# A change to a kernel

A Trainium2 kernel in raw Bass. Each change is traced through the code before it is run; then its result is given, and at the end why.

## The inputs

From the reference program:

~~~python
D_MODEL = 2048
BATCH = 1
SEQ = 256
DEPTH = 2
HEAD_DIM = 128
N_HEADS = D_MODEL // HEAD_DIM
A_Q_HEADS = N_HEADS // 2
A_KV_HEADS = A_Q_HEADS // 4
A_HALF_WINDOW = 128
B_HEADS = N_HEADS - A_Q_HEADS
B_CONFIGS = ((128, 1), (512, 4), (2048, 16))
C_HEADS = N_HEADS
GRID_W = 64
NA_KH = 8
NA_KW = 16
RMS_EPS = 1e-5
NEG = -1e30
A_Q_COLS = A_Q_HEADS * HEAD_DIM
A_KV_COLS = A_KV_HEADS * HEAD_DIM
B_COLS = B_HEADS * HEAD_DIM
AB_WIDTH = A_Q_COLS + B_COLS
AB_SPLITS = (A_Q_COLS,
             A_Q_COLS + A_KV_COLS,
             A_Q_COLS + 2 * A_KV_COLS,
             A_Q_COLS + 2 * A_KV_COLS + B_COLS,
             A_Q_COLS + 2 * A_KV_COLS + 2 * B_COLS,
             A_Q_COLS + 2 * A_KV_COLS + 3 * B_COLS)
AB_IN_COLS = A_Q_COLS + 2 * A_KV_COLS + 3 * B_COLS + AB_WIDTH
C_WIDTH = C_HEADS * HEAD_DIM
C_IN_COLS = 4 * C_WIDTH
DEPTH_2 = 1
POOL_WINDOWS = (2, 4, 8, 16)
POOL_GROUPS = 4
POOL_GROUP_DIM = D_MODEL // 16
GDN_HEAD_DIM = 128
GDN_CONV = 4
def setup_inputs(seed=0):
    out = dict(first_inputs(seed))
    for name, value in second_inputs(seed + 1).items():
        if name != "x":
            out[name + "_2"] = value
    return out
def setup_inputs(seed=0):
    import zlib
    import numpy as np
    out = dict(_drawn_inputs(seed))
    spreads = {}
    factors = {'ln_ab': 7.675,
     'sink_a': 4.877,
     'ln_c': 8.0,
     'rpb_c': 4.262,
     'norm1_w_2': 3.823,
     'pool_b_2': 64.0,
     'gdn_norm_w_2': 23.605,
     'lru_conv_b_2': 10.573,
     'lru_ba_2': 200.0,
     'lru_bx_2': 198.16,
     'norm2_w_2': 12.386,
     'final_norm_w_2': 22.687,
     'pool_scale_2': 7.782}
    for name, (base, spread) in spreads.items():
        noise = np.random.default_rng([zlib.crc32(name.encode()), seed]).standard_normal(out[name].shape)
        drawn = base * np.exp(spread * noise) if base else spread * noise
        out[name] = __import__('jax').numpy.asarray(drawn.astype(out[name].dtype))
    for name, factor in factors.items():
        out[name] = (out[name] * factor).astype(out[name].dtype)
    return out
~~~

## The kernel

This version passes the check below. Parts that the changes do not touch are left out, as marked.

~~~python
from contextlib import ExitStack
import concourse.bass as bass
from concourse import mybir
F32, FR = mybir.dt.float32, mybir.dt.float32r
ALU, ACT, AX_X = mybir.AluOpType, mybir.ActivationFunctionType, mybir.AxisListType.X
P = 128
S = 256
D = 2048
NT = S // P
NK = D // P
PANEL = 512
QK = 4
# ... lines 13 to 48 left out
U0, Q0, K0, V0, Z0, XR0, GR0, CONV0, SPARE0 = 0, 4, 10, 16, 22, 28, 34, 40, 58
SQ0 = CONV0 + 6
# ... lines 51 to 71 left out
def program(nc, a):
    ctx = ExitStack()
    with ctx:
# ... lines 75 to 85 left out
        ident = sb("ident", [P, P])
# ... lines 87 to 95 left out
        with nc.sbuf_tensor("proj", [P, 64, S], F32) as proj:
# ... lines 97 to 101 left out
        aux = ctx.enter_context(nc.psum_tensor("aux", [P, 4, PANEL], F32))
# ... lines 103 to 133 left out
        lru_pre, lru_sig, lru_ab, lru_m2, lru_mult, lru_gelu, lru_y = (
            sem(n) for n in ("lru_pre", "lru_sig", "lru_ab", "lru_m2", "lru_mult", "lru_gelu", "lru_y"))
# ... lines 136 to 142 left out
        decay_in, decay_cum, decay_arg, decay_exp, gram_ready, gram_masked = (
            sem(n) for n in ("decay_in", "decay_cum", "decay_arg", "decay_exp", "gram_ready", "gram_masked"))
        pack_masked, packed_rows, rows_spread, pool_split = (
            sem(n) for n in ("pack_masked", "packed_rows", "rows_spread", "pool_split"))
        level_masked, x_init, x_turned, x_copied, x_next, w1_ready, w1_out, z_ready_inv = (
            sem(n) for n in ("level_masked", "x_init", "x_turned", "x_copied",
                             "x_next", "w1_ready", "w1_out", "z_ready_inv"))
        x_back_mm, x_back, x_even = sem("x_back_mm"), sem("x_back"), sem("x_even")
# ... lines 151 to 173 left out
        window = lambda t: slice(t * KEYS_AT, t * KEYS_AT + KEYS)
        keys_of = lambda layer, t: window(t) if layer else slice(0, S)
# ... lines 176 to 189 left out
        xt = proj[:, 48:64, :]
        lnf = proj[:, 48:56, :].rearrange("p a s -> p (a s)")
        final_gain = work[:, 16:24, :].rearrange("p a s -> p (a s)")
        by_token = lambda v: v.rearrange("p (t a) s -> p t (a s)", t=NT)
        x_f = by_token(proj[:, 0:16, :])
        late = lambda m: ff_x[:, 4 * m:4 * m + 4, :, :].rearrange("p k a s -> p k (a s)")
        LAST = slice((N_OUT - 1) * PANEL, N_OUT * PANEL)
        LEFT, PIECES = slice(0, 768), (slice(768, 1408), slice(1408, D))
        scaled_tokens = lambda n: token_scale[:].unsqueeze(1).broadcast_to([P, n, S])
# ... lines 199 to 202 left out
        turned_v = lambda layer, n: layer == 0 and n == 0
        token_v = lambda layer, n: proj[:, value_tile(layer, n), :].rearrange("p (k d) -> p k d", k=NT)
        halves = lambda h: acc[:, h, :].rearrange("p (j a s) -> p j a s", j=2, a=2)
        tiles = lambda first, n: proj[:, first:first + n, :]
        blocks = lambda first, n: proj[:, first:first + n // 2, :].rearrange("p a (b s) -> p (a b) s", b=2)
        wblocks = lambda first, n: work[:, first:first + n // 2, :].rearrange("p a (b s) -> p (a b) s", b=2)
        consts = wblocks(20, 16)
        const = lambda i: consts[:, i, :]
        lru_w = wblocks(6, 12)
        counts = work[:, 12:16, :]
        pool_a, pool_b = work[:, 16:20, :], work[:, 0:3, :]
        gate_w = small[:, 64:256].rearrange("p (k n) -> p k n", k=NK)
        flat_proj = proj[:].rearrange("p a s -> p (a s)")
        first_gain = flat_proj[:, 48 * S - NK:48 * S]
        gw = ff_x[:, 0, :, :].rearrange("p a s -> p (a s)")[:, 0:24 * NK].rearrange("p (k n) -> p k n", k=NK)
        gw_hi, gw_lo = gw[:, :, 0:12], gw[:, :, 12:24]
        gates_t, fold_gates = work[0:24, 5, :], apart[0:24, APART - 16:APART - 4]
        inv_norm = lambda x: small[:, 8 + 8 * x:16 + 8 * x]
        eps = small[:, 62:63]
        by_head_tile = lambda v: v.rearrange("p (h t) -> p t h", t=NT)
        inv_q, inv_k = small[:, 8:20], by_head_tile(small[:, 20:32])
        go_norm, inv_q2 = small[:, 64:76], small[:, 76:88]
        decay_rows = lambda h: wblocks(26 + h % 2, 2)
        a_log, dt_bias, exp_a_log, c_neg, c_pos = (small[:, 32 + 6 * i:38 + 6 * i] for i in range(5))
        by_tile = lambda v: v.rearrange("p (t h) -> p t h", t=NT)
        g_x, g_u, g_w, g_eq, g_q, g_rc = (gates[:, 18 * i:18 * i + 18] for i in range(6))
        g_log, g_beta, g_cum, g_ncum = (by_tile(gates[:, 108 + 12 * i:120 + 12 * i]) for i in range(4))
        g_rest, g_nbeta = gates[:, 18:24], by_tile(gates[:, 36:48])
        g_beta1, g_beta2 = by_tile(gates[:, 54:66]), by_tile(gates[:, 66:78])
        bV = blocks(SPARE0, 12)
# ... lines 233 to 244 stand in the diff
        odd = lambda v, r: blocks_of(v, r)[:, :, :, 1, :]
        packed = lambda v, r: v.rearrange("p m (n b) -> p m n b", b=2 << r)
        x_bank = lambda g: (acc_bank(3), aux[:, 2, :], aux[:, 3, :])[g]
        by_row = lambda i: apart[:, 12 * BASE * i:12 * BASE * (i + 1)].rearrange("p (m j) -> p m j", m=12)
        b_rows, x_rows_inv, x_less = by_row(0), by_row(1), by_row(2)
        place = const(M_PLACE)[:, 0:BASE]
        select = squared[:].rearrange("p t n -> p (t n)").rearrange("p (k n) -> p k n", n=P)
        spread = lambda k: (aux[:, 0, 12 * BASE * (BASE - 1 - k):12 * BASE * (BASE - k)] if k >= BASE - 2 else
                            aux[:, 1, 12 * BASE * (BASE - 3 - k):12 * BASE * (BASE - 2 - k)]).rearrange(
            "p (m j) -> p m j", m=12)
        v_bank = lambda g: (aux[:, 2, :], aux[:, 3, :], acc_bank(2))[g]
        def row_of(vector, n):
            return bass.AP(tensor=vector.tensor, offset=0, ap=[[0, P], [1, n]])
        block = ctx.enter_context(nc.Block())
        def paired(eng, n, body, straight=1):
            for i in range(straight):
                body(i, i % 2)
            pairs = (n - straight) // 2
            if pairs:
                with eng.Fori(0, pairs) as r:
                    body(2 * r + straight, straight % 2)
                    body(2 * r + (straight + 1), straight % 2 ^ 1)
            if n % 2 == 0:
                body(n - 1, 1)
        @block.sync
        def _(sp):
            def load(gp, dst, src, chunks=range(4)):
                for c in chunks:
                    sp.wait_ge(lo_ready, 4 * gp - 3 + c)
                    sp.dma_start(dst(c), src(c)).then_inc(raw_landed[c], 16)
# ... lines 275 to 286 left out
            def load_x(i):
                cols = slice(i * PANEL, (i + 1) * PANEL)
                sp.dma_start(resid[:, :, cols], x_rows[:, :, cols]).then_inc(x_landed[i], 16)
# ... lines 290 to 321 left out
            sp.dma_start(ident[:], a["ident"]).then_inc(ident_landed, 16)
# ... lines 323 to 365 left out
            for half in range(2):
                load(AT_OUT2 + half, lambda c: raw[:, c], lambda c: out2_piece(*OUT2_PIECES[4 * half + c]))
# ... lines 368 to 370 left out
            with sp.Fori(0, FFN_GROUPS) as g:
                gp = g * N_FFN + AT_FFN
                for half in range(2):
                    with sp.Fori(0, 4) as q:
                        load_up(gp + q + 4 * half, up, g * D + q * PANEL + half * FFN_GROUPS * D)
# ... lines 376 to 383 left out
        def _(act):
            chain = Chain(act, act_chain)
            copy = lambda out, in_, **k: nc.scalar.activation(out, in_, ACT.Copy, **k)
            def split(gp, c, first=False):
# ... lines 388 to 390 left out
                copy(w_hi[:, c % 2], raw[:, c]).then_inc(hi_ready, 1)
            def low_to(gp, h, out, flip):
                act.wait_ge(w_used, 4 * gp + (2 * h + 2))
                copy(out, halves(h ^ flip)[:, :, 1, :]).then_inc(low_copied, 1)
# ... lines 395 to 418 left out
            def tile_pair(tile):
                return lambda h: proj[:, tile + 2 * h:tile + 2 * h + 2, :]
# ... lines 421 to 461 left out
            def high_of_x(k, i, gain, x_hi):
                act.wait_ge(turned, 4 * k + i - 3)
                for j in range(4):
# ... lines 465 to 468 left out
                    ins = copy(out, x, scale=params[:, gain + kb:gain + kb + 1])
# ... lines 470 to 497 left out
            def turn_out(layer, n, b):
# ... lines 499 to 502 left out
                if layer == 0:
                    copy(PT(b), aux[:, 3, :].rearrange("p (k s) -> p k s", k=NT)).then_inc(probs_out, 1)
                else:
                    copy(windows(flat_work, 8 + 2 * b), windows(flat_aux, 6)).then_inc(probs_out, 1)
# ... lines 507 to 514 left out
            def silu(j):
                z = proj[:, Z_TILE + 4 * j:Z_TILE + 4 * j + 4, :]
                nc.scalar.activation(z, z, ACT.Silu).then_inc(z_ready, 1)
            def high(layer, j):
                act.wait_ge(gated, 4 * layer + j + 1)
                out, y = ff_hi[:, 4 * j:4 * j + 4, :], proj[:, 4 * j:4 * j + 4, :]
                if layer == 1:
                    out, y = in_rows(out), from_columns(y)
                copy(out, y).then_inc(y_hi, 1)
# ... lines 524 to 540 left out
            def mixers(p, c):
                f = nc.scalar.activation
                bank = aux[:, 0, 2 * P:2 * P + 24].rearrange("p (t n) -> p t n", t=NT)
                if (p, c) == (0, 0):
                    act.wait_ge(mid_landed, 16 * 8)
                    copy(gw_hi, gate_w).then_inc(gw_high, 1)
                if (p, c) == (0, 3):
                    act.wait_ge(gates_mm, 1)
                    copy(gates_t, aux[0:24, 0, 0:S]).then_inc(gates_out, 1)
# ... lines 550 to 560 left out
                if 0 <= b < LRU_B:
                    act.wait_ge(lru_pre, b + 1)
                    pre = aux[:, 1 + b % 2, :]
                    f(proj[:, CONV0 + b, :], pre[:, 0:S], ACT.Sigmoid, bias=params[:, PR_BA + b:PR_BA + b + 1])
                    f(proj[:, CONV0 + 6 + b, :], pre[:, S:2 * S], ACT.Sigmoid,
                      bias=params[:, PR_BX + b:PR_BX + b + 1]).then_inc(lru_sig, 1)
                if (p, c) == (4, 0):
                    act.wait_ge(lru_sig, LRU_B)
                    act.wait_ge(gates_ready, 1)
                    for b in range(LRU_B):
                        f(proj[:, CONV0 + 12 + b, :], proj[:, CONV0 + b, :], ACT.Exp, scale=c_neg[:, b:b + 1])
                if (p, c) == (4, 1):
                    act.wait_ge(pool_mm, 1)
                    for b in range(LRU_B):
                        ins = f(work[:, b, :], proj[:, CONV0 + b, :], ACT.Tanh, scale=c_pos[:, b:b + 1])
# ... lines 576 to 583 left out
                for n in (2, 3) if at == 22 else (at - 20,) if 20 <= at < 38 and at != 23 else ():
                    if c == 0:
                        act.wait_ge(evacuated, 2 * (AT_IN2 + p))
                    copy(proj[:, CONV0 + n, :], proj[:, Q0 + n, :],
                         scale=params[:, PR_GDN_CONV + 54 + n:PR_GDN_CONV + 54 + n + 1]).then_inc(conv_begun, 1)
                if at in (23, 28, 32, 36):
                    x = (23, 28, 32, 36).index(at)
                    q = tiles(CONV0 + 4 * x, 4)
# ... lines 592 to 598 left out
                if 6 <= p < 9 and c == 3:
                    act.wait_ge(ss_eps, p - 5)
                    f(inv_norm(p - 6), inv_norm(p - 6), ACT.Sqrt).then_inc(ss_root, 1)
                if p >= 7 and c == 1:
                    act.wait_ge(decay_arg, p - 6)
                    for h in (2 * (p - 7), 2 * (p - 7) + 1):
                        D_ = gram(h)
                        f(D_[:, 0, :], D_[:, 0, :], ACT.Exp, bias=g_ncum[:, 0, h:h + 1])
                        f(D_[:, 1, :], aux[:, 0, (h % 2) * S + P:(h % 2) * S + S], ACT.Exp, bias=g_rest[:, h:h + 1])
                        f(D_[:, 2, :], D_[:, 2, :], ACT.Exp, bias=g_ncum[:, 1, h:h + 1])
                        for t in range(NT):
                            ins = f(gB[:, 2 * h + t, :], gB[:, 2 * h + t, :], ACT.Exp, bias=g_cum[:, t, h:h + 1])
                    ins.then_inc(decay_exp, 1)
            def middle():
                f = nc.scalar.activation
                bank4 = lambda v: v.rearrange("p (a b) -> p a b", a=4)
                act.wait_ge(conv_done, LRU_B + 18)
                f(tiles(CONV0 + 16, 2), tiles(CONV0 + 16, 2), ACT.Silu).then_inc(silu_done, 1)
                act.wait_ge(pool_y, 1)
                act.wait_ge(lru_y, 1)
                copy(act_hi[:, 0:POOL_G, :], tiles(U0, POOL_G)).then_inc(mid_hi, 1)
                copy(act_hi[:, POOL_G + GDN_H:NK, :], tiles(XR0, LRU_B)).then_inc(mid_hi, 1)
                def turned_inverse(g):
                    act.wait_ge(x_turned, g + 1)
                    copy(gXT[:, 4 * g:4 * g + 4, :], bank4(x_bank(g))).then_inc(x_copied, 1)
                def beta_values(g):
                    act.wait_ge(gv_turned, g + 1)
                    act.wait_ge(beta_ready, 1)
                    for m in range(4 * g, 4 * g + 4):
                        ins = copy(bV[:, m, :], v_bank(g)[:, (m % 4) * P:(m % 4 + 1) * P],
                                   scale=g_beta1[:, m % 2, m // 2:m // 2 + 1])
# ... lines 630 to 642 stand in the diff
                beta_values(2)
                act.wait_ge(evacuated, 2 * AT_OUT2)
                f(tiles(Z0, GDN_H), tiles(Z0, GDN_H), ACT.Silu).then_inc(silu_done, 1)
                turned_inverse(0)
                turned_inverse(1)
                for r in range(FIRST_ROUND, 5):
                    even_columns(r, 0)
                    if r == FIRST_ROUND:
                        turned_inverse(2)
                    even_columns(r, 1)
                    packed_product(r, 0)
                    even_columns(r, 2)
                    packed_product(r, 1)
                    packed_product(r, 2)
                for g in range(3):
                    act.wait_ge(w1_ready, 3 * (5 - FIRST_ROUND) + g + 1)
                    copy(gW1[upper, 4 * g:4 * g + 4, lower], bank4(aux[:, g, :])[upper, :, lower]).then_inc(w1_out, 1)
                split(AT_OUT2, 3)
                for j in range(3):
                    act.wait_ge(go_ready, j + 1)
                    f(tiles(SQ0 + 2 * j, 2), aux[:, j, :].rearrange("p (a s) -> p a s", a=2), ACT.Square
                      ).then_inc(go_sq, 1)
                act.wait_ge(go_eps, 1)
                f(go_norm, go_norm, ACT.Sqrt, bias=eps).then_inc(go_root, 1)
                split(AT_OUT2 + 1, 0)
                for j in range(3):
                    act.wait_ge(go_y, j + 1)
                    copy(act_hi[:, POOL_G + 2 * j:POOL_G + 2 * j + 2, :], tiles(K0 + 2 * j, 2)).then_inc(mid_hi, 1)
                split(AT_OUT2 + 1, 1)
            def ffn():
                def gelu(g, i):
# ... lines 674 to 697 left out
                def last_panels(gp):
# ... lines 699 to 702 left out
                    for c in range(2):
                        act.wait_ge(raw_landed[c], 16 * gp + 16)
                        copy(late(2 * c), raw[:, c]).then_inc(hi_ready, 1)
                    for c in range(2, 4):
                        act.wait_ge(raw_landed[c], 16 * gp + 16)
                        act.wait_ge(w_used, 4 * gp + c - 3)
                        copy(w_hi[:, c - 2], raw[:, c]).then_inc(hi_ready, 1)
                    summed_squares(4, gp - (N_OUT - 1), N_OUT - 2)
                    for t in range(NT):
# ... lines 712 to 719 left out
                        copy(resid[:, t, LEFT], x_f[:, t, LEFT], scale=rstd[:, t:t + 1]).then_inc(out_left, 1)
# ... lines 721 to 728 left out
            def first_high(i):
                act.wait_ge(xt_landed[i], 16)
                for kb in range(4 * i, 4 * i + 4):
                    ins = copy(act_hi[:, kb, :], xt[:, kb, :], scale=first_gain[:, kb:kb + 1])
# ... lines 733 to 739 left out
            for k in range(QK):
                act.wait_ge(*((x_begun_landed, 16) if k == 0 else (xt_landed[0], 16)))
                copy(act_hi[:, k, :], xt[:, k, :], scale=first_gain[:, k:k + 1]
                     ).then_inc(begun_x_hi if k < QK - 1 else hi_act, 1)
                act.wait_ge(piece_landed[k] if k < QK - 1 else raw_landed[0], 16)
                copy(w_hi[:, 0, k], raw[:, 0, k]).then_inc(begun_hi if k < QK - 1 else hi_ready, 1)
            def split_halves(c):
                act.wait_ge(piece_landed[c + 2], 16)
                copy(w_hi[:, c % 2, 0:2], raw[:, c, 0:2]).then_inc(begun_hi, 1)
                act.wait_ge(raw_landed[c], 16)
                copy(w_hi[:, c % 2, 2:4], raw[:, c, 2:4]).then_inc(hi_ready, 1)
# ... lines 751 to 765 left out
            def parameters(c):
                if c == 0:
                    act.wait_ge(params_turned, 3)
                    copy(params[:, 0:PR_END], aux[:, 2, 0:PR_END]).then_inc(params_ready, 1)
# ... lines 770 to 807 left out
        def _(dve):
# ... lines 809 to 812 left out
            def split(gp, c):
                dve.wait_ge(hi_ready, 4 * gp + c + 1)
                tt(w_lo[:, c % 2], raw[:, c], w_hi[:, c % 2].bitcast(F32), ALU.subtract).then_inc(lo_ready, 1)
# ... lines 816 to 846 left out
            def to_tokens(tile, bank):
                for t in range(NT):
                    ins = ts(proj[:, tile:tile + 4, t * P:(t + 1) * P], by_head(bank, t), rstd[:, t:t + 1], None, ALU.mult)
                ins.then_inc(evacuated, 2)
            def to_tile(tile, h, n, flip=0):
                out = proj[:, tile + 2 * h:tile + 2 * h + 2, :]
# ... lines 853 to 856 left out
            def add_resid(i, parity):
                cols = resid[:, :, bass.ds(i * PANEL, PANEL)]
                tt(cols, cols, acc[:, parity, :].rearrange("p (t n) -> p t n", t=NT), ALU.add).then_inc(evacuated, 2)
# ... lines 860 to 870 left out
            def diagonal(k, scale):
                if k > 0:
                    dve.wait_ge(scale_mm, k)
                tt(scale_diag[:], ident[:].unsqueeze(1).broadcast_to([P, NT, P]),
                   scale.unsqueeze(2).broadcast_to([P, NT, P]), ALU.mult).then_inc(scale_diag_ready, 1)
# ... lines 876 to 888 left out
            def sum_and_gain(gp0, gain, landed):
                def after(i, parity):
# ... lines 891 to 894 left out
                    cols = bass.ds(i * PANEL, PANEL)
                    tt(x_f[:, :, cols], resid[:, :, cols], gain[:, cols].unsqueeze(1).broadcast_to([P, NT, PANEL]),
# ... lines 897 to 909 left out
            def low_of_x(k, i, gain, x_hi, x_lo):
                dve.wait_ge(hi_act, 4 * k + i + 1)
                for j in range(4):
# ... lines 913 to 917 left out
                    ins = stt(out, x, params[:, gain + kb:gain + kb + 1], hi, ALU.mult, ALU.subtract)
# ... lines 919 to 966 left out
            def out_out(layer, n):
                dve.wait_ge(o_ready, HEADS * layer + n + 1)
                nc.vector.tensor_copy(proj[:, n, :], aux[:, 2, S:2 * S]).then_inc(o_out, 1)
# ... lines 970 to 982 left out
            def gate(layer, j):
# ... lines 984 to 986 left out
                y = proj[:, 4 * j:4 * j + 4, :]
                tt(y, y, proj[:, Z_TILE + 4 * j:Z_TILE + 4 * j + 4, :], ALU.mult).then_inc(gated, 1)
            def low(layer, j):
                dve.wait_ge(y_hi, 4 * layer + j + 1)
                four = slice(4 * j, 4 * j + 4)
                out, y, hi = ff_lo[:, four, :], proj[:, four, :], ff_hi[:, four, :].bitcast(F32)
                if layer == 1:
                    out, y, hi = in_rows(out), from_columns(y), in_rows(hi)
                tt(out, y, hi, ALU.subtract).then_inc(y_lo, 1)
# ... lines 996 to 1026 left out
            def conv_lru(b):
                conv_rows([proj[:, SPARE0 + b, :]], [proj[:, XR0 + b, :]],
                          [lambda j: params[:, PR_LRU_CONV + 6 * j + b:PR_LRU_CONV + 6 * j + b + 1]],
                          [params[:, PR_LRU_CB + b:PR_LRU_CB + b + 1]], 4).then_inc(conv_done, 1)
            def conv_qkv(n):
                dve.wait_ge(conv_begun, n + 1)
                conv_rows([proj[:, CONV0 + n, :]], [proj[:, Q0 + n, :]],
                          [lambda j: params[:, PR_GDN_CONV + 18 * j + n:PR_GDN_CONV + 18 * j + n + 1]],
                          [None], 4, begun=1).then_inc(conv_done, 1)
            def mixers(p, c):
                lru_a, m2, i_in, xc, gr = (tiles(t0, LRU_B) for t0 in (CONV0 + 12, XR0, CONV0 + 6, SPARE0, GR0))
# ... lines 1038 to 1045 left out
                if (p, c) == (0, 1):
                    tt(fold_gates, ident[0:24, 0:12], ident[0:24, 12:24], ALU.add)
                    dve.wait_ge(gw_high, 1)
                    tt(gw_lo, gate_w, gw_hi.bitcast(F32), ALU.subtract).then_inc(gw_low, 1)
# ... lines 1050 to 1081 left out
                if (p, c) == (2, 1):
                    dve.wait_ge(pool_mm, 1)
                    for g in range(POOL_G):
                        ins = ts(proj[:, U0 + g, :], aux[:, 2 + g // 2, (g % 2) * S:(g % 2 + 1) * S],
# ... lines 1086 to 1100 left out
                if (p, c) == (5, 1):
                    for b in range(LRU_B):
                        ins = nc.vector.tensor_tensor_scan(proj[:, SPARE0 + b, :], lru_a[:, b, :], i_in[:, b, :],
                                                           0.0, ALU.mult, ALU.add)
                    chain.link(ins)
                if (p, c) == (5, 3):
                    dve.wait_ge(lru_gelu, 1)
                    tt(m2, xc, gr, ALU.mult).then_inc(lru_y, 1)
                if p >= 7 and c == 0:
                    dve.wait_ge(decay_cum, p - 6)
                    for h in (2 * (p - 7), 2 * (p - 7) + 1):
# ... lines 1112 to 1114 left out
                        for t in range(NT):
                            ins = stt(gB[:, 2 * h + t, :], cum(t), -1.0, const(M_NAT), ALU.mult, ALU.add)
# ... lines 1117 to 1146 left out
            def middle():
                four = lambda v, g: v[:, 4 * g:4 * g + 4, :]
                bank4 = lambda v: v.rearrange("p (a b) -> p a b", a=4)
                def masked_gram(h):
# ... lines 1151 to 1154 left out
                    for t in range(NT):
                        ins = stt(gB[:, 2 * h + t, :], aux[:, h % 2, S + t * P:S + (t + 1) * P],
                                  g_beta2[:, t, h:h + 1], gB[:, 2 * h + t, :], ALU.mult, ALU.mult)
                    ins.then_inc(gram_masked, 1)
                def pack(g):
                    dve.wait_ge(pack_masked, g + 1)
                    nc.vector.tensor_reduce(b_rows[:, 4 * g:4 * g + 4, :], four(gBm, g).rearrange(
                        "p m (b j) -> p m j b", j=BASE), AX_X, ALU.add).then_inc(packed_rows, 1)
                def invert_blocks():
                    for k in range(BASE - 1, 0, -1):
                        if k in (BASE - 1, BASE - 3):
                            dve.wait_ge(rows_spread, 1 if k == BASE - 1 else 2)
                        less = x_less[:, :, 0:k]
                        chain.link(tt(less, spread(k)[:, :, 0:k], x_rows_inv[:, :, k:k + 1].broadcast_to([P, 12, k]),
                                      ALU.mult))
                        chain.link(tt(x_rows_inv[:, :, 0:k], x_rows_inv[:, :, 0:k], less, ALU.subtract))
                def unpack(g):
                    tt(four(gX, g).rearrange("p m (b j) -> p m b j", j=BASE),
                       x_rows_inv[:, 4 * g:4 * g + 4, :].unsqueeze(2).broadcast_to([P, 4, P // BASE, BASE]),
                       const(M_BLOCK).rearrange("p (b j) -> p b j", j=BASE).unsqueeze(1).broadcast_to(
                           [P, 4, P // BASE, BASE]), ALU.mult).then_inc(x_init, 1)
                dve.wait_ge(decay_exp, 3)
                for h in range(GDN_H):
                    masked_gram(h)
                chain.link(nc.vector.tensor_copy(x_rows_inv, place.unsqueeze(1).broadcast_to([P, 12, BASE])))
                for g in range(3):
                    pack(g)
                dve.wait_ge(w_used, 4 * AT_OUT2)
                to_tile(4 * IN2_PANELS[N_IN2 - 1], 1, LOW_IN2 + N_IN2 - 1)
                invert_blocks()
                for g in range(3):
                    unpack(g)
                split(AT_OUT2, 1)
                def better(r, last=False, amid=None):
                    n = 3 * (r - FIRST_ROUND)
# ... lines 1190 to 1196 stand in the diff
                        dve.wait_ge(x_back_mm, n + 3 + g + 1)
                        if last:
# ... lines 1199 to 1211 stand in the diff
                    better(r)
                better(4, last=True)
                for g in range(3):
                    dve.wait_ge(z_ready_inv, 3 * (5 - FIRST_ROUND) + g + 1)
                    corner = gXT[upper, 4 * g:4 * g + 4, lower]
                    tt(corner, corner, bank4(aux[:, g, :])[upper, :, lower], ALU.subtract).then_inc(x_next, 1)
                heads = lambda v, t: v[:, t * GDN_H:(t + 1) * GDN_H, :]
                six = lambda v: v[:, 0:GDN_H * P].rearrange("p (a b) -> p a b", a=GDN_H)
                dve.wait_ge(u_mm, 1)
                nc.vector.tensor_copy(heads(gU, 0), six(u_bank)).then_inc(u_out, 1)
                dve.wait_ge(carry_mm, 1)
                for h in range(GDN_H):
                    ins = stt(bV[:, 2 * h + 1, :], six(carry_bank)[:, h, :], g_nbeta[:, 1, h:h + 1], bV[:, 2 * h + 1, :],
                              ALU.mult, ALU.add)
                ins.then_inc(rhs_ready, 1)
                dve.wait_ge(u_mm, 2)
                nc.vector.tensor_copy(heads(gU, 1), six(u_bank)).then_inc(u_out, 1)
                split(AT_OUT2, 3)
                y = lambda j: tiles(K0 + 2 * j, 2)
                for j in range(3):
                    dve.wait_ge(go_sq, j + 1)
                    ins = nc.vector.tensor_reduce(go_norm[:, 4 * j:4 * j + 4], bank4(tiles(SQ0 + 2 * j, 2).rearrange(
                        "p a s -> p (a s)")), AX_X, ALU.add)
                chain.link(ins)
                tt(go_norm, go_norm, inv_q2, ALU.mult).then_inc(go_eps, 1)
                dve.wait_ge(go_root, 1)
                chain.link(nc.vector.reciprocal(go_norm, go_norm))
                chain.link(tt(go_norm, go_norm, inv_q, ALU.mult))
                for j in range(3):
                    tt(four(gW1, j), bank4(aux[:, j, :]),
                       go_norm[:, 4 * j:4 * j + 4].unsqueeze(2).broadcast_to([P, 4, P]), ALU.mult).then_inc(go_scaled, 1)
                def low_part(j):
                    dve.wait_ge(mid_hi, j + 3)
                    hi = act_hi[:, POOL_G + 2 * j:POOL_G + 2 * j + 2, :].bitcast(F32)
                    tt(act_lo[:, POOL_G + 2 * j:POOL_G + 2 * j + 2, :], y(j), hi, ALU.subtract).then_inc(gdn_split, 1)
# ... lines 1247 to 1256 left out
            def ffn():
# ... lines 1258 to 1300 left out
                def down(g, last=False):
                    gp = g * N_FFN + (AT_FFN + 8)
                    if last:
# ... lines 1304 to 1308 left out
                        for c in range(2):
                            dve.wait_ge(hi_ready, 4 * (gp + 3) + c + 1)
                            tt(late(2 * c + 1), raw[:, c], late(2 * c).bitcast(F32), ALU.subtract
# ... lines 1312 to 1335 left out
            def first_low(i):
                dve.wait_ge(hi_act, i + 1)
                for kb in range(4 * i, 4 * i + 4):
                    ins = stt(act_lo[:, kb, :], xt[:, kb, :], first_gain[:, kb:kb + 1],
                              act_hi[:, kb, :].bitcast(F32), ALU.mult, ALU.subtract)
                ins.then_inc(lo_act, 1)
            for k in range(QK):
                last = k == QK - 1
                dve.wait_ge(*((hi_act, 1) if last else (begun_x_hi, k + 1)))
                stt(act_lo[:, k, :], xt[:, k, :], first_gain[:, k:k + 1], act_hi[:, k, :].bitcast(F32),
                    ALU.mult, ALU.subtract).then_inc(lo_act if last else begun_x_lo, 1)
                dve.wait_ge(*((hi_ready, 1) if last else (begun_hi, k + 1)))
                tt(w_lo[:, 0, k], raw[:, 0, k], w_hi[:, 0, k].bitcast(F32), ALU.subtract
                   ).then_inc(lo_ready if last else begun_lo, 1)
            def split_halves(c):
                dve.wait_ge(begun_hi, QK - 1 + c)
                tt(w_lo[:, c % 2, 0:2], raw[:, c, 0:2], w_hi[:, c % 2, 0:2].bitcast(F32), ALU.subtract).then_inc(begun_lo, 1)
                dve.wait_ge(hi_ready, c + 1)
                tt(w_lo[:, c % 2, 2:4], raw[:, c, 2:4], w_hi[:, c % 2, 2:4].bitcast(F32), ALU.subtract).then_inc(lo_ready, 1)
# ... lines 1355 to 1380 left out
            def scales_by_column(c):
                if c == 2:
                    rows = token_scale[:].rearrange("p (t n) -> p t n", t=NT)
                    chain.link(tt(scale_diag[:], rows, ident[:].unsqueeze(1).broadcast_to([P, NT, P]), ALU.mult))
# ... lines 1385 to 1414 left out
            for t in range(NT):
                one = slice(t, t + 1)
# ... lines 1417 to 1428 left out
        def _(pool):
            chain = Chain(pool, pool_chain)
            copy = nc.gpsimd.tensor_copy
# ... lines 1432 to 1434 left out
                nc.gpsimd.tensor_tensor(values, values, windows(flat_work, 26), ALU.add).then_inc(bias_masked, 1)
            pool.wait_ge(mask_landed, 16)
            with pool.Fori(0, HEADS // 4) as j:
                for i in range(4):
                    mask(4 * j + i, i % 2)
            pool.wait_ge(evacuated, 2 * (AT_IN2 + 1))
            pool.wait_ge(mid_landed, 16 * 8)
            add, mul, sub = ALU.add, ALU.mult, ALU.subtract
            tt = nc.gpsimd.tensor_tensor
            u = tiles(U0, POOL_G)
            for k, (out, src) in enumerate(((pool_a, u), (pool_b, pool_a[:, 1:4, :]),
                                            (pool_a[:, 2:4, :], pool_b[:, 1:3, :]),
                                            (pool_b[:, 2:3, :], pool_a[:, 3:4, :]))):
                w = 2 ** k
                copy(out[:, :, 0:w], src[:, :, 0:w])
                chain.link(tt(out[:, :, w:S], src[:, :, w:S], src[:, :, 0:S - w], add))
            sums = (pool_a[:, 0, :], pool_b[:, 0, :], pool_a[:, 2, :], pool_b[:, 2, :])
            for g, d in enumerate(sums):
                ins = tt(d, d, counts[:, g, :], mul)
            chain.link(ins)
            for g, d in enumerate(sums):
                ins = tt(d, d, u[:, g, :], sub)
            ins.then_inc(pool_d, 1)
            for k in range(1, BASE):
                tt(select[:, k, :], const(M_BLOCK), place[:, k:k + 1].broadcast_to([P, P]), mul)
            def pack_mask(g):
                pool.wait_ge(gram_masked, 2 * g + 2)
                tt(gBm[:, 4 * g:4 * g + 4, :], gB[:, 4 * g:4 * g + 4, :],
                   const(M_BELOW).unsqueeze(1).broadcast_to([P, 4, P]), mul).then_inc(pack_masked, 1)
            def lru_low(first, end):
                hi = act_hi[:, POOL_G + GDN_H + first:POOL_G + GDN_H + end, :].bitcast(F32)
                tt(act_lo[:, POOL_G + GDN_H + first:POOL_G + GDN_H + end, :], tiles(XR0 + first, end - first), hi, sub
# ... lines 1467 to 1472 stand in the diff
            pool.wait_ge(mid_hi, 2)
            lru_low(2, LRU_B)
            for r in range(FIRST_ROUND, 5):
                for g in range(3):
                    if r == FIRST_ROUND:
                        pool.wait_ge(packed_rows, g + 1)
# ... lines 1479 to 1492 stand in the diff
                    pool.wait_ge(evacuated, 2 * (g * N_FFN + i) + 2 * (AT_FFN + 5))
                    y = ff_gate[:, bass.ds(4 * i, 4), :]
                    hi, lo = act_hi[:, bass.ds(4 * i, 4), :], act_lo[:, bass.ds(4 * i, 4), :]
                    copy(hi, y).then_inc(ff_val, 1)
                    pool.wait_ge(ff_val, 4 * g + i + 1)
                    tt(lo, y, hi.bitcast(F32), sub).then_inc(ff_split, 1)
        @block.tensor
        def _(pe):
            mm = nc.tensor.matmul
            def first_panel():
                out = lambda t: acc[:, 0, t * PANEL:(t + 1) * PANEL]
                def piece(c, ks, x_hi, x_lo, high, low):
                    x = lambda v, k, t: v[:, 4 * c + k, t * P:(t + 1) * P]
                    pe.wait_ge(*x_hi)
                    pe.wait_ge(*high)
                    for k in ks:
                        for t in range(NT):
                            mm(out(t), x(act_hi, k, t), w_hi[:, c % 2, k, :], start=(c == 0 and k == 0), stop=False)
                    pe.wait_ge(*x_lo)
                    for k in ks:
                        for t in range(NT):
                            mm(out(t), x(act_lo, k, t), w_hi[:, c % 2, k, :], start=False, stop=False)
                    pe.wait_ge(*low)
                    for k in ks:
                        for t in range(NT):
                            ins = mm(out(t), x(act_hi, k, t), w_lo[:, c % 2, k, :], start=False,
                                     stop=(c == 3 and k == QK - 1))
                    return ins
                for k in range(QK - 1):
                    piece(0, (k,), (begun_x_hi, k + 1), (begun_x_lo, k + 1), (begun_hi, k + 1), (begun_lo, k + 1))
# ... lines 1523 to 1643 left out
            def turn(k, i, rows):
                if i >= 2:
                    pe.wait_ge(lo_act, 4 * k + i - 1)
                for j in range(4):
                    for t in range(NT):
                        ins = nc.tensor.transpose(aux[:, 2 * (i % 2) + j // 2, (j % 2) * S + t * P:(j % 2) * S + (t + 1) * P],
                                                  rows[:, t, (4 * i + j) * P:(4 * i + j + 1) * P], ident[:])
# ... lines 1651 to 1670 left out
            def turn_params():
# ... lines 1672 to 1674 left out
                for i in range(3):
                    n = a[f"rows{i}"].shape[0]
                    nc.tensor.transpose(aux[:, 2, at:at + n], work[0:n, i, 0:P], ident[0:n, 0:n]
# ... lines 1678 to 1694 left out
            def turn_v_and_scores(layer, n, b):
                n0 = HEADS * layer
                pe.wait_ge(evacuated, 2 * needs(layer, n))
                q, k = proj[:, n, :], proj[:, key_tile(layer, n), :]
                early = lambda m: isinstance(n, int) and n < m and layer == 0
                if turned_v(layer, n):
                    for at in range(2 * NT):
                        v = proj[:, AB_V(4 * (at // NT)), :]
                        ins = nc.tensor.transpose(aux[:, 2, at * P:(at + 1) * P],
                                                  v[:, at % NT * P:(at % NT + 1) * P], ident[:])
# ... lines 1705 to 1712 left out
            def turn_probs(layer, n, b):
# ... lines 1714 to 1717 left out
                for t in range(NT):
                    for k in range(NT):
                        ins = nc.tensor.transpose(aux[:, 3, k * S + t * P:k * S + (t + 1) * P],
                                                  E(b)[:, t, k * P:(k + 1) * P], ident[:])
# ... lines 1722 to 1781 left out
            def mixers(p, c):
# ... lines 1783 to 1808 left out
                if 0 <= b < LRU_B:
# ... lines 1810 to 1815 left out
                    mm(bank[:, 0:S], lru_w[:, b, :], proj[:, SPARE0 + b, :], start=True, stop=True)
                    mm(bank[:, S:2 * S], lru_w[:, LRU_B + b, :], proj[:, SPARE0 + b, :], start=True, stop=True
# ... lines 1818 to 1839 left out
            def middle():
                pe.wait_ge(silu_done, 3)
                pe.wait_ge(decay_exp, 3)
                for h in range(GDN_H):
                    q, k = proj[:, CONV0 + h, :], proj[:, CONV0 + 6 + h, :]
# ... lines 1845 to 1853 left out
                def turn_inverse(g):
                    pe.wait_ge(x_init, g + 1)
                    for i in range(4):
                        ins = nc.tensor.transpose(x_bank(g)[:, i * P:(i + 1) * P], gX[:, 4 * g + i, :], ident[:])
                    ins.then_inc(x_turned, 1)
                def turn_values(g):
                    for m in range(4 * g, 4 * g + 4):
                        ins = nc.tensor.transpose(v_bank(g)[:, (m % 4) * P:(m % 4 + 1) * P],
                                                  proj[:, CONV0 + 12 + m // 2, (m % 2) * P:(m % 2 + 1) * P], ident[:])
                    ins.then_inc(gv_turned, 1)
                def spread_rows(ks):
                    for k in ks:
                        ins = mm(spread(k), select[:, k, :], b_rows, start=True, stop=True)
                    ins.then_inc(rows_spread, 1)
                pe.wait_ge(evacuated, 2 * AT_OUT2 - 1)
                out_parts(0, 0, 4)
                pe.wait_ge(silu_done, 4)
                pe.wait_ge(gram_masked, GDN_H)
                turn_values(0)
                turn_values(1)
                out_parts(0, 4, 6)
                pe.wait_ge(packed_rows, 3)
                spread_rows((BASE - 1, BASE - 2))
                spread_rows(range(BASE - 3, 0, -1))
                pe.wait_ge(silu_done, 5)
                pe.wait_ge(evacuated, 2 * AT_OUT2)
                turn_values(2)
                out_parts(1, 0, 3)
                pe.wait_ge(gv_ready, 2)
                for g in range(3):
                    turn_inverse(g)
                pe.wait_ge(gv_ready, 3)
                def better(r):
                    n = 3 * (r - FIRST_ROUND)
                    for g in range(3):
                        pe.wait_ge(level_masked, n + g + 1)
                        if r == FIRST_ROUND:
# ... lines 1891 to 1913 stand in the diff
                    for g in range(3):
                        pe.wait_ge(level_masked, n + g + 1)
# ... lines 1916 to 1922 stand in the diff
                            ins = nc.tensor.transpose(half_bank(g)[upper, i, upper], gXT[upper, 4 * g + i, upper],
                                                      ident[upper, upper])
                        ins.then_inc(x_back_mm, 1)
                    for g in range(3):
                        pe.wait_ge(w1_out, n + g + 1)
                        pe.wait_ge(x_back, n + g + 1)
                        for i in range(4):
                            m = 4 * g + i
                            ins = mm(aux[upper, g, i * P + P // 2:(i + 1) * P], gX[upper, m, upper], gW1[upper, m, lower],
                                     start=True, stop=True)
                        ins.then_inc(z_ready_inv, 1)
                for r in range(FIRST_ROUND, 5):
                    better(r)
                last_better()
                out_parts(1, 3, 6)
                pe.wait_ge(x_next, 3 * (6 - FIRST_ROUND))
                for h in range(GDN_H):
                    ins = mm(u_bank[:, h * P:(h + 1) * P], gXT[:, 2 * h, :], bV[:, 2 * h, :], start=True, stop=True)
                ins.then_inc(u_mm, 1)
                out_parts(2, 0, 1)
                pe.wait_ge(u_out, 1)
                for h in range(GDN_H):
                    ins = mm(carry_bank[:, h * P:(h + 1) * P], gram(h)[:, 3, :], gU[:, h, :], start=True, stop=True)
                ins.then_inc(carry_mm, 1)
                out_parts(2, 1, 3)
                pe.wait_ge(rhs_ready, 1)
                for h in range(GDN_H):
                    ins = mm(u_bank[:, h * P:(h + 1) * P], gXT[:, 2 * h + 1, :], bV[:, 2 * h + 1, :],
                             start=True, stop=True)
                ins.then_inc(u_mm, 1)
# ... lines 1953 to 1963 left out
                for j in range(3):
                    pe.wait_ge(go_scaled, j + 1)
                    for i in range(4):
                        ins = nc.tensor.transpose(norm_bank(j)[:, i * P:(i + 1) * P], gW1[:, 4 * j + i, :], ident[:])
# ... lines 1968 to 1999 left out
def shape_constants():
# ... lines 2001 to 2023 left out
    return {
        "ident": np.eye(P, dtype=np.float32),
# ... lines 2026 to 2028 left out
        "counts": np.ascontiguousarray(np.broadcast_to(counts, (P, POOL_G, S)), dtype=np.float32),
# ... lines 2030 to 2066 left out
~~~

## The check

Each version is built for the chip and then run in the instruction-level simulator with its race detector on. The run must end, and the outputs must be finite and agree with the reference within bounds. A version can fail by a data race, a semaphore race, a deadlock, NaN or inf, wrong values, a read of memory that it has not written, or a refusal by the build. The simulator fills memory that was never written with NaN and refuses most reads of bytes that still belong to an earlier tile. The race detector takes semaphore waits and drains, with what follows from them, as order. Queue order serves between TensorE's matmuls and transposes, except in the row-tile case below; on another engine it does not order a compute instruction's write after an earlier compute instruction's read, whatever the distance. It also counts as data races, when nothing orders them, two engines on one PSUM bank and 32-partition quadrant, reads included; two matmuls from different row tiles of one tiling mode into one bank and quadrant; and two Pool instructions in which different Q7 cores both read or both write the same 16 partitions, the cores being counted from each operand's start partition. A wait on an engine's compute instruction covers its earlier compute instructions. Most reads of SBUF or PSUM bytes last written under another tensor's name are refused, padding included.

## Change 1, to the kernel above

~~~diff
--- before.py
+++ after.py
@@ -233,12 +233,22 @@
         gB, gX, gXT = blocks(Q0, 12), blocks(K0, 12), blocks(V0, 12)
         gU = blocks(CONV0 + 12, 12)
         gBm, gW1 = blocks(CONV0, 12), blocks(GR0, 12)
+        gB_odd, gX_even = (wide_of.rearrange("p (m b) -> p m b", m=12) for wide_of in (
+            proj[:, CONV0:CONV0 + 3, :].rearrange("p a s -> p (a s)"),
+            proj[:, CONV0 + 3:CONV0 + 6, :].rearrange("p a s -> p (a s)")))
+        of_pair = lambda v, q: v[:, 2 * q:2 * q + 2, :]
+        flat_pair = lambda v, q: of_pair(v, q).rearrange("p m b -> p (m b)")
+        two = lambda v: v.rearrange("p (a b) -> p a b", a=2)
+        w1_pairs = lambda g: aux[:, g, 0:S]
+        z_pairs = lambda g: aux[:, g, S:2 * S]
+        two_halves = (slice(0, P // 2), slice(P // 2, P))
         gram = lambda h: wblocks(2 * h, 4)
         u_bank, carry_bank = (aux[:, b:b + 2, :].rearrange("p b n -> p (b n)") for b in (2, 0))
         norm_bank = lambda j: aux[:, (3, 0, 1)[j], :]
         acc_bank = lambda i: acc[:, i // 2, (i % 2) * PANEL:(i % 2 + 1) * PANEL]
         back_bank = lambda g: aux[:, 3, :] if g == 2 else acc_bank(2 + g)
         half_bank = lambda g: back_bank(g).rearrange("p (a b) -> p a b", a=4)
+        back_pairs = lambda g: back_bank(g)[:, 0:S]
         upper, lower = slice(0, P // 2), slice(P // 2, P)
         blocks_of = lambda v, r: v.rearrange("p m (n a b) -> p m n a b", a=2, b=2 << r)
         even = lambda v, r: blocks_of(v, r)[:, :, :, 0, :]
@@ -630,13 +640,15 @@
                     ins.then_inc(gv_ready, 1)
                 def packed_product(r, g):
                     act.wait_ge(w1_ready, 3 * (r - FIRST_ROUND) + g + 1)
-                    copy(gW1[upper, 4 * g:4 * g + 4, upper], bank4(aux[upper, g, 0:2 * P])).then_inc(w1_out, 1)
+                    for half in two_halves:
+                        ins = copy(gW1[half, 2 * g:2 * g + 2, half], two(w1_pairs(g))[half, :, half])
+                    ins.then_inc(w1_out, 1)
                 def even_columns(r, g):
                     if r == FIRST_ROUND:
                         act.wait_ge(x_copied, g + 1)
                     else:
                         act.wait_ge(x_next, 3 * (r - FIRST_ROUND) + g - 2)
-                    copy(packed(gBm[:, 4 * g:4 * g + 4, lower], r), even(gXT[:, 4 * g:4 * g + 4, :], r)).then_inc(x_even, 1)
+                    copy(packed(gX_even[:, 4 * g:4 * g + 4, :], r), even(gXT[:, 4 * g:4 * g + 4, :], r)).then_inc(x_even, 1)
                 beta_values(0)
                 beta_values(1)
                 split(AT_OUT2, 2)
@@ -1190,7 +1202,7 @@
                     for g in range(3):
                         dve.wait_ge(z_ready_inv, n + g + 1)
                         cols = odd(four(gXT, g), r)
-                        tt(cols, cols, packed(bank4(aux[:, g, :])[:, :, upper], r), ALU.subtract).then_inc(x_next, 1)
+                        tt(cols, cols, packed(bank4(z_pairs(g)), r), ALU.subtract).then_inc(x_next, 1)
                     if amid:
                         amid()
                     for g in range(3):
@@ -1199,13 +1211,13 @@
                             nc.vector.tensor_copy(gX[upper, 4 * g:4 * g + 4, upper], half_bank(g)[upper, :, upper]
                                                   ).then_inc(x_back, 1)
                         else:
-                            nc.vector.tensor_copy(four(gX, g)[upper], half_bank(g)[upper]).then_inc(x_back, 1)
+                            nc.vector.tensor_copy(of_pair(gX, g), two(back_pairs(g))).then_inc(x_back, 1)
                 def half_split(c, k):
                     dve.wait_ge(hi_ready, 4 * AT_OUT2 + c + 1)
                     return tt(w_lo[:, c % 2, k:k + 2], raw[:, c, k:k + 2], w_hi[:, c % 2, k:k + 2].bitcast(F32), ALU.subtract)
                 for g in range(3):
                     dve.wait_ge(x_back_mm, g + 1)
-                    nc.vector.tensor_copy(four(gX, g)[upper], half_bank(g)[upper]).then_inc(x_back, 1)
+                    nc.vector.tensor_copy(of_pair(gX, g), two(back_pairs(g))).then_inc(x_back, 1)
                 better(FIRST_ROUND, amid=lambda: half_split(2, 0))
                 better(FIRST_ROUND + 1, amid=lambda: half_split(2, 2).then_inc(lo_ready, 1))
                 for r in range(FIRST_ROUND + 2, 4):
@@ -1467,6 +1479,8 @@
                    ).then_inc(pool_split, 1)
             pack_mask(0)
             pool.wait_ge(mid_hi, 1)
+            for half, other in (two_halves, two_halves[::-1]):
+                nc.gpsimd.memset(gW1[half, 0:6, other], 0.0)
             tt(act_lo[:, 0:POOL_G, :], tiles(U0, POOL_G), act_hi[:, 0:POOL_G, :].bitcast(F32), sub).then_inc(pool_split, 1)
             pack_mask(1)
             pack_mask(2)
@@ -1479,14 +1493,14 @@
                     else:
                         pool.wait_ge(w1_ready, 3 * (r - FIRST_ROUND) + g - 2)
                     four = lambda v: v[:, 4 * g:4 * g + 4, :]
-                    tt(packed(four(gBm)[:, :, upper], r), even(four(gB), r),
+                    tt(packed(four(gB_odd), r), even(four(gB), r),
                        even(consts[:, M_LEVEL + 1 + r:M_LEVEL + 2 + r, :].broadcast_to([P, 4, P]), r), mul
                        ).then_inc(level_masked, 1)
                 if r == FIRST_ROUND:
                     lru_low(0, 2)
             for g in range(3):
                 pool.wait_ge(w1_ready, 3 * (4 - FIRST_ROUND) + g + 1)
-                tt(gBm[:, 4 * g:4 * g + 4, upper], gB[:, 4 * g:4 * g + 4, upper],
+                tt(gB_odd[:, 4 * g:4 * g + 4, :], gB[:, 4 * g:4 * g + 4, upper],
                    const(M_LEVEL + 6)[:, upper].unsqueeze(1).broadcast_to([P, 4, P // 2]), mul).then_inc(level_masked, 1)
             with pool.Fori(0, FFN_GROUPS) as g:
                 with pool.Fori(0, 4) as i:
@@ -1891,23 +1905,20 @@
                             pe.wait_ge(x_copied, g + 1)
                         else:
                             pe.wait_ge(x_next, n + g - 2)
-                        for i in range(4):
-                            m = 4 * g + i
-                            ins = mm(aux[upper, g, i * P // 2:(i + 1) * P // 2], gBm[:, m, upper],
-                                     odd(gXT[:, m:m + 1, :], r)[:, 0], start=True, stop=True)
+                        for q in (2 * g, 2 * g + 1):
+                            ins = mm(two(w1_pairs(g))[:, q % 2, :], flat_pair(gB_odd, q),
+                                     odd(of_pair(gXT, q), r), start=True, stop=True)
                         ins.then_inc(w1_ready, 1)
                     for g in range(3):
                         pe.wait_ge(x_even, n + g + 1)
-                        for i in range(4):
-                            ins = nc.tensor.transpose(half_bank(g)[upper, i, :], gBm[:, 4 * g + i, lower], ident[:])
+                        for q in (2 * g, 2 * g + 1):
+                            ins = nc.tensor.transpose(two(back_pairs(g))[:, q % 2, :], flat_pair(gX_even, q), ident[:])
                         ins.then_inc(x_back_mm, 1)
                     for g in range(3):
                         pe.wait_ge(w1_out, n + g + 1)
                         pe.wait_ge(x_back, n + g + 1)
-                        for i in range(4):
-                            m = 4 * g + i
-                            ins = mm(aux[:, g, i * P:(i + 1) * P], gX[upper, m, :],
-                                     gW1[upper, m:m + 1, upper].broadcast_to([P // 2, NT, P // 2]), start=True, stop=True)
+                        for q in (2 * g, 2 * g + 1):
+                            ins = mm(two(z_pairs(g))[:, q % 2, :], gX[:, q, :], gW1[:, q, :], start=True, stop=True)
                         ins.then_inc(z_ready_inv, 1)
                 def last_better():
                     n = 3 * (5 - FIRST_ROUND)
@@ -1916,7 +1927,7 @@
                         pe.wait_ge(x_next, n + g - 2)
                         for i in range(4):
                             m = 4 * g + i
-                            ins = mm(aux[upper, g, i * P + P // 2:(i + 1) * P], gBm[:, m, upper], gXT[:, m, lower],
+                            ins = mm(aux[upper, g, i * P + P // 2:(i + 1) * P], gB_odd[:, m, :], gXT[:, m, lower],
                                      start=True, stop=True)
                         ins.then_inc(w1_ready, 1)
                         for i in range(4):
~~~

### Trace

1. The diff, hunk by hunk.
- Hunk 1: new views. `gB_odd` is `proj` rows CONV0..CONV0+2 (40–42) as [P,12,64]. `gX_even` is rows 43–45 as [P,12,64]. `w1_pairs(g)` is `aux[:, g, 0:256]`, `z_pairs(g)` is `aux[:, g, 256:512]`, `back_pairs(g)` is `back_bank(g)[:, 0:256]`.
- Hunk 2 (ACT): `packed_product` makes two copies, one per partition half, and the last one increments `w1_out`. `even_columns` writes `gX_even` instead of the lower columns of `gBm`.
- Hunk 3 (DVE): the subtract reads `z_pairs(g)`. The copies back write `gX` slots 2g, 2g+1 on all partitions.
- Hunk 4 (Pool): two new memsets of `gW1[half, 0:6, other]`.
- Hunk 5 (Pool): the level masks write `gB_odd`.
- Hunk 6 (PE): paired matmuls and transposes. `last_better` reads `gB_odd`.

2. Does the arithmetic hold? For pair q the stationary operand is [128,128], the packed columns of matrices 2q and 2q+1. The moving operand `odd(of_pair(gXT, q), r)` streams 2×64 columns. Output block (a,b) is B_a^T·X_b, and ACT keeps only `[half, :, half]`, the two diagonal blocks. With zeros off the diagonal, `gW1[:, q, :]` is block diagonal. The transpose puts matrix 2q on partitions 0–63 and matrix 2q+1 on 64–127, so `mm(z, gX[:, q], gW1[:, q])` gives columns 0–63 for 2q and 64–127 for 2q+1. `bank4(z_pairs(g))` is [P,4,64] with index 2(q%2)+a, which is matrix 4g+index. The values agree with the old form.

3. Do the zeros survive? The rounds write only the diagonal blocks. The last step writes `gW1[upper, 4g:4g+4, lower]`, which falls on zeroed bytes. It waits `w1_ready >= 3*(5-FIRST_ROUND)+g+1`, an increment that follows all round-4 matmuls on TensorE. After that only `gW1[upper, m, lower]` is read, until `go_scaled` rewrites the whole.

4. Are the memsets ordered against other engines? `gW1` slots 0–5 are rows GR0..GR0+2 (34–36). The last printed reader is `tt(m2, xc, gr, ALU.mult).then_inc(lru_y, 1)`. ACT waits `lru_y, 1` before its first `mid_hi` increment, and Pool waits `mid_hi, 1` just above the memsets. The PE reads of the zeros come after `pe.wait_ge(level_masked, ...)`, a later Pool instruction, which covers the memsets.

5. Are the memsets ordered against each other? They are neighbours on the Pool queue, and neither has an increment or a wait.
- First: `gW1[0:64, 0:6, 64:128]`, start partition 0. Second: `gW1[64:128, 0:6, 0:64]`, start partition 64.
- Counted from each start partition, cores 0–3 serve partitions 0–63 in the first and partitions 64–127 in the second.
- The two partition ranges are disjoint, so these two instructions form no pair under the check's rule.

6. The second memset against the other Pool instructions.
- The next line is `tt(act_lo[:, 0:POOL_G, :], tiles(U0, POOL_G), ...)`, on 128 partitions from partition 0. Its write to partitions 64–79 goes through core 4, 80–95 core 5, and so on up to core 7.
- The second memset writes partitions 64–79 through core 0, 80–95 core 1, 96–111 core 2 and 112–127 core 3.
- So different cores write the same 16 partitions in two Pool instructions. The check counts exactly this as a data race, and the rule names partitions, not bytes.
- Is there an order between them? No wait stands between the memset and the `tt`. The Trainium skill, GPSIMD Engine Reference, states that consecutive Pool instructions are no barrier between the Q7 cores, and that a wait on the earlier one's completion semaphore orders them.
- Backwards: `pack_mask(0)` writes `gBm` on partitions 0–127, core 4 on 64–79. The wait `mid_hi, 1` comes from ACT, whose printed waits (`conv_done`, `pool_y`, `lru_y`) do not follow from `pack_masked`. That pair is unordered too.
- The first memset starts at partition 0, so its cores match the full-width instructions and it is clean. Every other printed Pool operand also starts at partition 0; the second memset is the first printed one that does not.
- Finding: an unordered pair on every schedule, as soon as Pool enters this stretch.

7. `gX_even` over `gBm` slots 6–11 (rows 43–45): is `pack` finished? `even_columns(FIRST, g)` waits `x_copied`, which follows `x_turned`, then `x_init` from `unpack`. That DVE instruction comes after all three `pack(g)` and covers them. In later rounds the write of group g follows `x_next`, `z_ready_inv`, and so the PE transposes of the round before.

8. `gB_odd` over `gBm` slots 0–5.
- Group 0 is row 40, which is `gBm` slots 0–1, read by `pack(0)`; the wait is `packed_rows >= 1`.
- Group 1 is row 41, slots 2–3, also read by `pack(0)`.
- Group 2 is row 42, slots 4–5, read by `pack(1)`; the wait is `packed_rows >= 3`.
- All three are covered. In later rounds the wait `w1_ready >= 3(r-FIRST_ROUND)+g-2` equals n_prev+g+1, the matmul that read the same group.

9. `gX` slots. In the first round the copy for g writes slots 2g, 2g+1 after `x_back_mm >= g+1`. All `turn_inverse` reads precede that on TensorE. Later copies wait `n+3+g+1`, a transpose of the next round that follows all z matmuls of the current one. The last copy writes `gX[upper, 4g:4g+4, upper]` after increments in `last_better`, which follow round 4's z matmuls.

10. PSUM bank g holds both w1 and z.
- The z matmul waits `w1_out >= n+g+1`. That increment is on the second ACT copy and covers the first.
- The next w1 matmul waits `x_next >= n+g-2`, after the DVE read of z.
- The next ACT read follows `w1_ready`.
- The Trainium skill, PSUM — Partial Sum Buffer, states that a first matmul clears written-bits over the bank but not data. Every matmul here has `start=True, stop=True`, so nothing depends on old bits.
- The paired matmuls use all 128 rows, so there is no row-tile conflict among them. Back banks are now written on all partitions, after `x_back` was waited on by the previous round's z matmuls.

11. Legality. Each matmul has K=128, M=128, N=128 into one bank. ACT's second copy reads and writes from partition 64. The memsets target SBUF only. The increment counts of `w1_out`, `w1_ready`, `x_back`, `x_back_mm` and `z_ready_inv` are unchanged, and no space is added.

12. Weighing. Values, counts and cross-engine orders close in steps 2–4 and 7–11. The one open item is step 6: the memset that starts at partition 64 shares partitions 64–127 with the full-width Pool writes on either side, through different cores and with no wait. It does not depend on the schedule and comes before any inversion round. The forecast is a data race reported on the Pool queue.

Verdict before the run: it fails with a data race (chance of passing: 10 in 100).

### Result

The version failed with a data race.

~~~text
RaceCondition: Serialization hazard (Pool instruction with Q7 core 4 writing SBUF partitions 64-79 then Pool instruction with Q7 core 0 writing SBUF partitions 64-79): the earlier instruction is Pool instruction #48 and engine Pool is only synchronized with Pool instructions through #40 when the current instruction issues; two Q7 cores both reading, or both writing, the same 16 SBUF partitions at the same time can corrupt data and hang the Pool engine (seen on trn2 hardware). Make the Pool engine wait for the earlier instruction's completion before it issues the current one.
Earlier instruction:
I-5941 :  PL TensorTensor wait:S[gram_masked]>=2 out=[dt.float32@proj_set+10240:[[16384, 128], [1, 512]]] in=[dt.float32@proj_set+1024:[[16384, 128], [1, 512]], dt.float32@work_set+5120:[[7168, 128], [0, 4], [1, 128]]] op=AluOpType.mult  update:S[pack_masked]++1
Current instruction:
I-5944 :  PL Memset out=[dt.float32@proj_set+1057280:[[16384, 64], [128, 6], [1, 64]]] mode=Const constant=0 
~~~

## Trying a fix

Step 6 found it: `pack_mask(0)`, Pool instruction #48, writes partitions 64-79 through core 4; the memset of `gW1[64:128, 0:6, 0:64]` uses core 0, with Pool synchronized only through #40. One memset from partition 0 restores matching cores on both sides without a wait.

~~~diff
--- before.py
+++ after.py
@@ -1480,6 +1480,5 @@
             pack_mask(0)
             pool.wait_ge(mid_hi, 1)
-            for half, other in (two_halves, two_halves[::-1]):
-                nc.gpsimd.memset(gW1[half, 0:6, other], 0.0)
+            nc.gpsimd.memset(gW1[:, 0:6, :], 0.0)
             tt(act_lo[:, 0:POOL_G, :], tiles(U0, POOL_G), act_hi[:, 0:POOL_G, :].bitcast(F32), sub).then_inc(pool_split, 1)
             pack_mask(1)
~~~

Core k now writes partitions 16k to 16k+15 in the memset, as in its full-width neighbours. The new bytes are the diagonal blocks of the same rows 34-36. Their old reader precedes `lru_y` and so `mid_hi`; the ACT writes follow `w1_ready`, which follows `level_masked` after the memset. No count or space changes. A fault hidden in the later paired rounds remains the main risk, though steps 7 to 10 hold. Chance of passing: 88 in 100.

The patched version passed the check.

The run confirms that one memset from partition 0, in its old place, passes the check; the patched version was not run on a chip. The patch cures the fault: the cores match those of the Pool instructions on either side, and no wait is added. The diagonal blocks are now zeroed too, and ACT overwrites them before they are read. No part of the change is given up, and no other printed Pool operand needs mending.

## Why change 1 failed

The check's own rule decides: two Pool instructions whose different Q7 cores write the same 16 partitions need a wait or an explicit drain between them, whatever bytes they touch. Before the change every printed Pool operand started at partition 0, so each 16 partitions stayed with one core and this rule asked for no wait.

The message reports corruption and hangs on trn2; this kernel was not run on a chip.

The trace in hindsight. The forecast of a data race was right. Step 6 decided it, with the right cores and partitions. It led with the following `tt(act_lo...)` pair; the message names the pair listed second, `pack_mask(0)`, and bears out that `mid_hi` does not order it. The forward pair was not reported, and the patched version lacks it.

Step 1 counts six hunks where the diff has eight: it joins the two for DVE and the two for PE. Step 3, "falls on zeroed bytes": true of slots 0–5 only; the copy spans slots 0–11. Step 11, "Each matmul has K=128, M=128, N=128": the changed matmul in `last_better` has K=128, M=64, N=64.

Step 4's "last printed reader" left open what the left-out lines hold; the patched version passes with the memset still behind `mid_hi, 1`. That pass also supports the values and counts in the simulator.

To carry over. When a change adds a Pool instruction whose operand starts at a partition other than 0, count its Q7 cores from that start and compare them with those of the Pool instructions before and after it on the same partitions, reads with reads and writes with writes. Disjoint bytes alone do not satisfy the check; disjoint bytes with the same core on each 16 shared partitions, or a wait on completion, do.
